# A change to a kernel

A Trainium2 kernel in raw Bass. Each change is traced through the code before it is run; then its result is given, and at the end why.

## The inputs

From the reference program:

~~~python
D_MODEL = 1024
BATCH = 1
SEQ = 256
DEPTH = 2
CHUNK = 64
N_A_LAYERS = DEPTH // 2
N_B_LAYERS = DEPTH - N_A_LAYERS
EPS = 1e-6
MA_HEADS = 8
MA_QK = 64
MA_V = D_MODEL // MA_HEADS
MA_CONV = 4
MA_QK_COLS = 2 * MA_HEADS * MA_QK
MA_PROJ = MA_QK_COLS + 2 * D_MODEL + 2 * MA_HEADS
SB_HEADS = 16
SB_DIM = D_MODEL // SB_HEADS
SB_BLOCK = 128
PEER_HEADS = 8
PEER_NKEYS = 128
PEER_EXPERTS = PEER_NKEYS * PEER_NKEYS
PEER_QDIM = 256
PEER_TOPK = 16
PEER_BLOCK = 128
N_EVEN = (DEPTH + 1) // 2
N_ODD = DEPTH // 2
DIFF_HEADS = 4
DIFF_QK_DIM = 64
DIFF_V_DIM = 2 * DIFF_QK_DIM
ATTN_Q_BLOCK = 128
MOBA_HEADS = 4
MOBA_HEAD_DIM = 128
MOBA_BLOCK = 256
MOBA_TOPK = 3
MOBA_Q_CHUNK = 64
DIFF_QK_W = DIFF_HEADS * 2 * DIFF_QK_DIM
DIFF_V_W = DIFF_HEADS * DIFF_V_DIM
MOBA_W = MOBA_HEADS * MOBA_HEAD_DIM
HY_IN_W = 2 * DIFF_QK_W + DIFF_V_W + 3 * MOBA_W
HY_MIX_W = DIFF_V_W + MOBA_W
GLA_HEADS = 4
GLA_K_W = D_MODEL // 2
GLA_V_W = D_MODEL
GLA_DK = GLA_K_W // GLA_HEADS
LN_EPS = 1e-5
def setup_inputs(seed=0):
    out = dict(first_inputs(seed))
    for name, value in second_inputs(seed + 1).items():
        if name != "x":
            out[name + "_2"] = value
    return out
def setup_inputs(seed=0):
    import zlib
    import numpy as np
    out = dict(_drawn_inputs(seed))
    spreads = {}
    factors = {'ada_b': 3.009,
     'norm_mix_g': 5.918,
     'norm_ffn_g': 4.028,
     'ma_hnorm_g': 7.322,
     'kv_ada_b': 8.0,
     'kv_norm_g': 7.892,
     'k_norm_g': 8.0,
     'sb_q_norm_g': 8.0,
     'diff_lambda_2': 2.998,
     'diff_subln_2': 30.19,
     'gla_b_gate_2': 8.0,
     'gla_norm_2': 26.594}
    for name, (base, spread) in spreads.items():
        noise = np.random.default_rng([zlib.crc32(name.encode()), seed]).standard_normal(out[name].shape)
        drawn = base * np.exp(spread * noise) if base else spread * noise
        out[name] = jnp.asarray(drawn.astype(out[name].dtype))
    for name, factor in factors.items():
        out[name] = (out[name] * factor).astype(out[name].dtype)
    return out
~~~

## The kernel

This version passes the check below. Parts that the changes do not touch are left out, as marked.

~~~python
import math
import numpy as np
import concourse.bass as bass
from concourse import mybir
from concourse.alu_op_type import AluOpType as ALU
from contextlib import ExitStack
D = 1024
# ... lines 8 to 14 stand in the diff
HIDE = 1e30
# ... lines 16 to 22 left out
FIRST = {}
POS, ADA_POS, KINDS, BOUNDS = [], [], [], []
for _name, _pattern, _n in SEGMENTS:
    FIRST[_name] = len(POS)
    BOUNDS.append((_pattern, len(KINDS), len(KINDS) + len(_pattern) * _n))
    for _kind in _pattern * _n:
# ... lines 29 to 38 stand in the diff
HEAD, BODY = 28, 24
# ... lines 40 to 44 left out
def slot(pos):
    return pos % RING
def full(pos):
    return 16 * (pos // RING + 1)
# ... lines 49 to 52 left out
def build(nc, io, out):
# ... lines 54 to 60 left out
    with ctx:
        def sem(name):
            return ctx.enter_context(nc.semaphore(name))
        def sbuf(name, shape, dtype=fp32):
            return ctx.enter_context(nc.sbuf_tensor(name, shape, dtype))
        ring = sbuf("weight_ring", [128, RING, D])
# ... lines 67 to 70 left out
        wsplit = sbuf("weight_split", [128, SPLITS, 2, D], fp32r)
        hTsplit = sbuf("hT_split", [128, 2, 8, T], fp32r)
        hidden = sbuf("hidden_split", [128, 3, 2, T], fp32r)
        mods = sbuf("mods", [128, ADA_ROWS, 8])
        gains = sbuf("gains", [128, len(NORMS), 8])
        ln_cols = sbuf("ln_columns", [128, 2 * len(LN_TURNS), 8])
        ROUTE, EDGE = T * 128, T * 128 + 768 + D
        with nc.sbuf_tensor("below_q_input", [128, ROUTE - 16 * T], fp32), nc.sbuf_tensor("q_input_split", [128, 2, 8, T], fp32r) as q_input:
            pass
        arena = sbuf("arena", [128, EDGE])
        ps = ctx.enter_context(nc.psum_tensor("ps", [128, 8, 512], fp32))
        edge_a, edge_b = arena[:, ROUTE:ROUTE + 768], arena[:, ROUTE + 768:EDGE]
        rows = arena[:, 0:3 * D].rearrange("p (r n) -> p r n", r=3)
        tok = arena[:, 3 * D:5 * D].rearrange("p (a n) -> p a n", a=TB)
# ... lines 85 to 87 left out
        HIGH, REST = 0, 1
# ... lines 89 to 111 left out
        after_dve = Chain(dve, "dve_step_done")
        after_act = Chain(act, "act_step_done")
        tile_full = [sem(f"tile_full{s}") for s in range(RING)]
        tiles_used = sem("tiles_used")
# ... lines 116 to 125 left out
        gate_spread = sem("gate_spread")
        gate_ready = sem("gate_ready")
        rows_in = sem("rows_in")
        x_half = sem("x_first_half_ready")
# ... lines 130 to 136 stand in the diff
        rms_bias = sem("rms_bias_ready")
# ... lines 138 to 144 stand in the diff
        turned_out = sem("turned_out")
        high_ready = sem("weight_high_ready")
        split_ready = sem("weight_split_ready")
        x_split_ready = sem("hT_split_ready")
# ... lines 149 to 155 left out
        def passes(out_, stationary, moving, start, stop):
            order = ((HIGH, HIGH), (HIGH, REST), (REST, HIGH))
            for n, (s_part, m_part) in enumerate(order):
                mm = pe.matmul(out_, stationary(s_part), moving(m_part), start=start and n == 0, stop=stop and n == 2,
                               skip_group_check=True)
            return mm
        def splits_until(eng, n):
            eng.wait_ge(split_ready, n)
        def high(n, i=0, step=1):
            d = stride(POS, n, step, 2) if not isinstance(i, int) else 0
            act.wait_ge(tile_full[slot(POS[n])], i * (16 * d // RING) + full(POS[n]))
            if n >= SPLITS:
                act.wait_ge(tiles_used, i * step + (n - SPLITS + 1))
            act.activation(wsplit[:, n % SPLITS, HIGH, :], ring[:, slot(POS[n]), :], ACT.Copy).then_inc(high_ready, 1)
# ... lines 170 to 172 left out
        def rest(eng, n, i=0, step=1):
            eng.wait_ge(high_ready, i * step + (n + 1))
            w = wsplit[:, n % SPLITS]
            eng.tensor_tensor(w[:, REST, :], ring[:, slot(POS[n]), :], w[:, HIGH, :].bitcast(fp32), ALU.subtract).then_inc(split_ready, 1)
        def rests_pool(n0, count):
            if n0:
                splits_until(pool, n0)
# ... lines 180 to 200 stand in the diff
                tile(c, None).then_inc(tiles_used, 1)
# ... lines 202 to 208 stand in the diff
                mm.then_inc(half_done, 1)
                tile(5, 1).then_inc(tiles_used, 1)
                tile(6, 1, (0,))
                tile(7, 1, (0,)).then_inc(third_done, 1)
                tile(6, 1, (1,)).then_inc(tiles_used, 1)
                tile(7, 1, (1,)).then_inc(tiles_used, 1)
        def lin_cols(n, dst, i=0, step=1, turn=None, moving=hTsplit):
            pe.wait_ge(split_ready, i * step + (n + 1))
            w = wsplit[:, n % SPLITS]
            for c in range(8):
# ... lines 219 to 236 stand in the diff
            act.activation(gate_w(HIGH), src, ACT.Copy).then_inc(gate_w_high, 1)
        def gate_w_dve(n, src):
            dve.wait_ge(gate_w_high, n + 1)
# ... lines 240 to 248 stand in the diff
        def turn_pe(n, src):
            for g in range(4):
                tb, cg = divmod(g, 2)
# ... lines 252 to 265 stand in the diff
            return v[:, 4 + 2 * m:6 + 2 * m, :]
        def turn_act(n):
            high = hTsplit[:, HIGH]
            for tb in range(TB):
                act.wait_ge(turned, 4 * n + 2 * tb + 1)
                act.activation(half_of(high, tb), ps[:, 4 + tb, :].rearrange("p (q t) -> p q t", q=4), ACT.Copy).then_inc(turned_out, 1)
            act.wait_ge(turned, 4 * n + 4)
            for m in range(2):
                act.activation(pair_of(high, m), ps[:, 6 + m, :].rearrange("p (c t) -> p c t", c=2), ACT.Copy).then_inc(turned_out, 1)
# ... lines 275 to 334 stand in the diff
        rstd = stat[:, 6:8]
# ... lines 336 to 339 left out
        def rms_act(k, n0=None):
# ... lines 341 to 346 left out
            if k == 0:
                act.wait_ge(ones_set, 3)
                square(0, 0, slice(0, D))
                square(1, 1, slice(0, D))
                root(0, 1, 0, rms_eps)
# ... lines 352 to 357 stand in the diff
            act.wait_ge(x_third, k)
            square(1, 1, slice(0, 512))
            act.wait_ge(x_ready, k)
# ... lines 361 to 384 stand in the diff
            dve.wait_ge(third_done, k + 1)
            gated_sum(1, slice(0, 512), x_third)
            dve.wait_ge(tiles_used, done_tiles)
            gated_sum(1, slice(512, D), x_ready)
            if rms is not None:
                rms_bias_dve(rms)
                rms_tok_dve(rms, 0)
                rms_tok_dve(rms, 1)
        def ln_act(k, n0=None, turn=None, normed=None, beside=None):
            def root(tb):
                act.wait_ge(ln_var, 2 * k + tb + 1)
                act.activation(std[:, tb:tb + 1], agg[:, tb, 1:2], ACT.Sqrt, bias=ln_eps).then_inc(ln_std, 1)
            sqrt_table_act()
            if turn is None:
                for tb in range(TB):
# ... lines 400 to 417 stand in the diff
            y = ps[:, bank + 2 * tb:bank + 2 * tb + 2, :].rearrange("p a b -> p (a b)")
            return dve.scalar_tensor_tensor(out=x[:, tb, columns], in0=x[:, tb, columns], scalar=ALPHA, in1=y[:, columns], op0=ALU.mult, op1=ALU.add)
        def ln_half_stats_dve(tb, half):
            return dve.bn_stats(bn[:, tb, half, :], x[:, tb, 512 * half:512 * half + 512])
        def ln_var_dve(tb):
# ... lines 423 to 455 stand in the diff
                    dve.wait_ge(turned, 4 * turn + 4)
# ... lines 457 to 468 left out
        def last_norm_dve(k, done_tiles):
            dve.wait_ge(rows_in, 16 * 2 * (k + 1))
            for tb in range(TB):
# ... lines 472 to 475 left out
                after_dve(ln_sum_dve(tb, slice(0, D)))
                after_dve(ln_half_stats_dve(tb, 0), ln_half_stats_dve(tb, 1))
# ... lines 478 to 499 stand in the diff
        def ada_dve(a, acc, i=0, rows=1, positions=ADA_POS):
            c = a % 8
            d = stride(positions, a, 8 * rows, 2) if not isinstance(i, int) else 0
            dve.wait_ge(tile_full[slot(positions[a])], i * (16 * d // RING) + full(positions[a]))
# ... lines 504 to 509 left out
        def mod_sum_pe(row, acc, bank, i=0):
# ... lines 511 to 516 left out
        def mod_out_dve(row, bank, i=0):
# ... lines 518 to 520 left out
        def scale_dve(norm):
            k, _, scale = NORMS[norm]
# ... lines 523 to 532 left out
        def gate_act(k, bank, dst):
            act.wait_ge(gate_spread, k + 1)
# ... lines 535 to 541 stand in the diff
# ... lines 542 to 563 left out
            def turn(i, first):
                for j in range(PAIRS):
                    up(j + 2, 2 + 2 * j, i, not first or j >= 1)
# ... lines 567 to 573 stand in the diff
# ... lines 574 to 577 left out
            first, second, third = ((n - 3, 2 * n - 3), (n - 2, 2 * n - 2), (n - 1, 2 * n - 1))
# ... lines 579 to 665 left out
        ml_gate = ml(D)
# ... lines 667 to 678 left out
        ML_O = FIRST["mlstm_out"]
# ... lines 680 to 880 left out
        def mlstm_dve():
# ... lines 882 to 997 left out
            rest(dve, ML_O + 6)
# ... lines 999 to 1005 stand in the diff
# ... lines 1006 to 1041 left out
            return pr_cols[:, n, t0:t1].unsqueeze(2).broadcast_to([128, t1 - t0, 128])
# ... lines 1043 to 1049 stand in the diff
            rests_pool(FIRST[f"peer{l}q"] + 3, 13)
            rests_pool(FIRST[f"up{l}"], HEAD)
        def peer_pe(l, turn):
            tq, tu, td = FIRST[f"peer{l}q"], FIRST[f"up{l}"], FIRST[f"down{l}"]
            norm_turn_pe(turn)
            pe.wait_ge(pr_par, 32 * (l + 1))
            def score(s):
# ... lines 1057 to 1059 left out
                for tb in range(TB):
# ... lines 1061 to 1067 stand in the diff
                lin_cols(tq + s, ps[:, s % 2, 0:T])
# ... lines 1069 to 1104 left out
            def down(j, i=0, start=False, stop=False, tb=None, halves=(0, 1)):
# ... lines 1106 to 1109 left out
                for b in range(TB) if tb is None else (tb,):
                    for half in halves:
                        mm = passes(ps[:, 2 * b + half, :], lambda part: hidden[:, j % 3, part, b * 128:(b + 1) * 128],
                                    lambda part: w[:, part, half * 512:(half + 1) * 512], start, stop)
                if tb != 0 and 1 in halves:
# ... lines 1115 to 1121 stand in the diff
                    if j == 120:
                        gate_spread_pe(1, 6)
            else:
                for j in range(BODY):
                    down(j, start=j == 0)
# ... lines 1127 to 1133 stand in the diff
            down(125, tb=0)
# ... lines 1135 to 1141 left out
        def peer_act(l, turn, norm, scaled):
# ... lines 1143 to 1149 stand in the diff
                    act.wait_ge(pr_topped, 16 * l + s - 1)
                act.activation(pr_s[:, s % 2], ps[:, 2 + s % 2, 0:T].rearrange("p (a n) -> p a n", a=2), ACT.Copy).then_inc(pr_s_out, 1)
# ... lines 1152 to 1222 left out
            gate_act(3 if l else 1, 6, edge_b)
# ... lines 1224 to 1230 stand in the diff
            def top16(src, spare, val, idx):
# ... lines 1232 to 1351 left out
                down_rest(j)
# ... lines 1353 to 1359 stand in the diff
        sb_gg = sb(2)
# ... lines 1361 to 1365 left out
        sb_gate = sb(D)
# ... lines 1367 to 1371 left out
        SB_T = FIRST["sb"]
# ... lines 1373 to 1375 left out
# ... lines 1376 to 1382 stand in the diff
            pool.memset(sb_f, 1.0).then_inc(sb_ones, 1)
        def sb_pe():
# ... lines 1385 to 1398 left out
            for c in range(8):
# ... lines 1400 to 1406 stand in the diff
# ... lines 1407 to 1478 left out
            lin_rows(FIRST["sb_out"], 0, None, True, split=sb_or)
# ... lines 1480 to 1486 stand in the diff
# ... lines 1487 to 1495 left out
            def q_in_place(n, v):
                k, shift, _ = NORMS["mix1"]
                return act.activation(v, v, ACT.Identity, scale=gains[:, k, n:n + 1], bias=mods[:, shift, n:n + 1])
            sqrt_table_act()
            act.wait_ge(sb_gg_r, 1)
            for c in range(8):
                act.wait_ge(tiles_used, SB_T + c + 1)
                square(c, c % 2)
                act.activation(sb_kT[:, c, :], ps[:, c % 2, 0:T], ACT.Copy).then_inc(sb_raw, 1)
# ... lines 1505 to 1519 stand in the diff
# ... lines 1520 to 1574 left out
# ... lines 1575 to 1595 stand in the diff
                after_dve(dve.reciprocal(r, r))
# ... lines 1597 to 1632 left out
# ... lines 1633 to 1639 stand in the diff
# ... lines 1640 to 1651 left out
        HY_T = FIRST["hy"]
# ... lines 1653 to 1663 left out
# ... lines 1664 to 1671 stand in the diff
                pool.dma_start(dst, src).then_inc(hy_par, 16)
# ... lines 1673 to 1786 left out
        def hy_act():
# ... lines 1788 to 1868 left out
# ... lines 1869 to 1877 stand in the diff
# ... lines 1878 to 1883 left out
            def rotated(u):
# ... lines 1885 to 1887 left out
                first = dve.tensor_tensor(hy_t[:, 0], hy_x[:, u % 2], cos, ALU.mult)
# ... lines 1889 to 1990 left out
# ... lines 1991 to 1997 stand in the diff
            else:
                pool.wait_ge(x_ready, 4)
# ... lines 2000 to 2004 left out
        def mlp_act(n, turn):
# ... lines 2006 to 2008 left out
            else:
# ... lines 2010 to 2023 stand in the diff
        gl_low = gl(T, parts=16)
# ... lines 2025 to 2039 left out
        GL_T = FIRST["gla"]
# ... lines 2041 to 2050 left out
                    pool.wait_ge(tiles_used, FIRST["mlp0"] + 6 + 6 * lvl + 3 * n)
# ... lines 2052 to 2057 left out
        def gla_pe():
            norm_turn_pe(7, x)
            pe.wait_ge(gl_par, 16 * 5)
# ... lines 2061 to 2067 stand in the diff
                    pe.wait_ge(gl_low_r, 1)
                    for h in range(4):
# ... lines 2070 to 2076 stand in the diff
# ... lines 2077 to 2160 left out
        def gla_gate_act():
            act.wait_ge(gl_par, 16 * 5)
# ... lines 2163 to 2169 stand in the diff
            after_act(act.activation(gl_l, gl_l, ACT.Exp, scale=-1.0))
            act.activation(gl_l, gl_l, ACT.Ln, bias=1.0).then_inc(gl_ln, 1)
            highs_act(GL_T + 4, 4)
            def decay(lvl):
# ... lines 2174 to 2177 left out
                second = gla_halves(lvl, gl_qd[:, lvl])[1]
                act.activation(second, second, ACT.Exp, scale=1.0 / 16).then_inc(gl_e, 1)
            def col_out(c):
                act.wait_ge(tiles_used, GL_C + c + 1)
                if c < 4:
                    dst, scale = gl_r[:, c], 1.0
# ... lines 2184 to 2249 left out
        def gla_dve():
# ... lines 2251 to 2257 stand in the diff
            for h in range(4):
# ... lines 2259 to 2380 left out
            rstd(3, 1)
# ... lines 2382 to 2388 stand in the diff
            eng.dma_start(x[:], io["x"]).then_inc(x_in, 16)
            eng.dma_start(c_col, io["c"]).then_inc(c_in, 16)
# ... lines 2391 to 2415 left out
        def _(eng):
# ... lines 2417 to 2430 left out
# ... lines 2431 to 2443 stand in the diff
        def _(eng):
            eng.wait_ge(consts_in, 32)
# ... lines 2446 to 2502 left out
    blank, full = np.zeros((128, 128), bool), np.ones((128, 128), bool)
# ... lines 2504 to 2507 left out
    done = np.where(later, f(0), f(1))
# ... lines 2509 to 2514 left out
        half = dim // 2
# ... lines 2516 to 2538 left out
    split = np.concatenate([
        col_tiles(ml[:, :D]), row_tiles(ml[:, D:2 * D]), col_tiles(ml[:, 2 * D:3 * D]), row_tiles(a["ma_w_out"][0]),
        col_tiles(a["peer_w_q"][0]), up_tiles(a["peer_u"][0]), down_tiles(a["peer_v"][0]),
        col_tiles(a["kv_w"][:, :D]), col_tiles(a["sb_w_q"][0]), row_tiles(a["kv_w"][:, D:]), row_tiles(a["sb_w_out"][0]),
        col_tiles(a["peer_w_q"][1]), up_tiles(a["peer_u"][1]), down_tiles(a["peer_v"][1]),
        hy_cols[[0, 4, 8, 12]], row_tiles(np.concatenate([hy[:, D:D + 512], hy[:, 2 * D + 512:]], 1)), hy_cols[[1, 5, 9, 13, 2, 6, 10, 14, 3, 7, 11, 15]],
# ... lines 2545 to 2572 left out
def kernel(**inputs):
# ... lines 2574 to 2580 stand in the diff
    r = run_bass_kernel_spmd(nc, [{"in_" + k: v for k, v in arrays.items()}], core_ids=[0])
    return r.results[0]["out"]
~~~

## The check

Each version is built for the chip and then run in the instruction-level simulator with its race detector on. The run must end, and the outputs must be finite and agree with the reference within bounds. A version can fail by a data race, a semaphore race, a deadlock, NaN or inf, wrong values, a read of memory that it has not written, or a refusal by the build. The simulator fills memory that was never written with NaN and refuses most reads of bytes that still belong to an earlier tile. The race detector takes semaphore waits and drains, with what follows from them, as order. Queue order serves between TensorE's matmuls and transposes, except in the row-tile case below; on another engine it does not order a compute instruction's write after an earlier compute instruction's read, whatever the distance. It also counts as data races, when nothing orders them, two engines on one PSUM bank and 32-partition quadrant, reads included; two matmuls from different row tiles of one tiling mode into one bank and quadrant; and two Pool instructions in which different Q7 cores both read or both write the same 16 partitions, the cores being counted from each operand's start partition. A wait on an engine's compute instruction covers its earlier compute instructions. Most reads of SBUF or PSUM bytes last written under another tensor's name are refused, padding included.

## Change 1, to the kernel above

~~~diff
--- before.py
+++ after.py
@@ -8,7 +8,7 @@
 T = 256
 TB = T // 128
 RING = 4
-SPLITS = 3
+SPLITS = 4
 EPS = 1e-6
 LN_EPS = 1e-5
 ALPHA = 4.0 ** 0.25
@@ -29,10 +29,8 @@
         (POS if _kind == "s" else ADA_POS).append(len(KINDS))
         KINDS.append(_kind)
 ADA_ROWS = len(ADA_POS) // 8
-OUT_PARTS = (5, 5, 5, 4, 5, 4, 5, 5, 5)
-OUT_BASE = [sum(OUT_PARTS[:n]) for n in range(len(OUT_PARTS))]
-SPLIT_BASE = {n: sum(k for m, k in enumerate(OUT_PARTS[:n]) if m != 3) for n in range(len(OUT_PARTS)) if n != 3}
-SPLIT_WAITS = {True: {0: 2, 2: 3, 4: 4, 6: 5}, False: {0: 2, 4: 3, 6: 4}}
+TAIL = 3
+SPLIT_TURNS = (0, 1, 2, 4, 5, 6, 7, 8)
 NORMS = {"mix0": (0, 0, 1), "ffn0": (1, 3, 4), "kv": (2, 8, 9), "mix1": (3, 6, 7), "ffn1": (4, 11, 12)}
 LN_TURNS = {6: 0, 7: 1, 8: 2}
 GATE_ROW = (2, 5, 10, 13)
@@ -130,7 +128,6 @@
         x_ready = sem("x_ready")
         x_affine = sem("x_affine_ready")
         x_third = sem("x_third_quarter_ready")
-        unit_first = sem("unit_first_quarter_ready")
         unit_third = sem("unit_third_quarter_ready")
         half_done = sem("first_half_rows_done")
         third_done = sem("third_quarter_rows_done")
@@ -138,7 +135,6 @@
         rms_std = sem("rms_std_ready")
         ln_var = sem("ln_var_ready")
         ln_std = sem("ln_std_ready")
-        ln_rstd = sem("ln_first_rstd_ready")
         squares_ready = sem("squares_ready")
         src_ready = sem("src_ready")
         turned = sem("turned")
@@ -180,21 +176,22 @@
             for n in range(n0, n0 + count):
                 rest(pool, n)
         def chunk_split(turn, c):
-            if turn is not None:
-                waits = SPLIT_WAITS[OUT_PARTS[turn] == 5]
-                if c in waits:
-                    pe.wait_ge(x_split_ready, SPLIT_BASE[turn] + waits[c])
-        def lin_rows(n0, bank, turn=None, tail=False, split=None, split0=0, between=None, rows_of=lambda part, c: hTsplit[:, part, c, :]):
+            waits = {0: 2, 4: 3, 6: 4} if turn == 5 else {0: 1, 2: 2, 4: 3, 6: 4}
+            if turn is not None and c in waits:
+                pe.wait_ge(x_split_ready, 4 * SPLIT_TURNS.index(turn) + waits[c])
+        def lin_rows(n0, bank, turn=None, tail=False, split=None, split0=0, between=None, bank_free=None, rows_of=lambda part, c: hTsplit[:, part, c, :]):
             def tile(c, tb, halves=(0, 1)):
                 if tb in (None, 0):
                     pe.wait_ge(split_ready, n0 + c + 1)
                 w = wsplit[:, (n0 + c) % SPLITS]
                 for b in range(TB) if tb is None else (tb,):
+                    if c == 0 and b == 1 and bank_free is not None:
+                        pe.wait_ge(*bank_free)
                     for half in halves:
                         mm = passes(ps[:, bank + 2 * b + half, :], lambda part: rows_of(part, c)[:, b * 128:(b + 1) * 128],
                                     lambda part: w[:, part, half * 512:(half + 1) * 512], c == 0, c == 7)
                 return mm
-            for c in range(8 - SPLITS if tail else 8):
+            for c in range(8 - TAIL if tail else 8):
                 chunk_split(turn, c)
                 if split is not None:
                     pe.wait_ge(split, split0 + c + 1)
@@ -202,7 +199,7 @@
                 if between is not None:
                     between(c)
             if tail:
-                for c in range(8 - SPLITS, 8):
+                for c in range(8 - TAIL, 8):
                     if split is not None:
                         pe.wait_ge(split, split0 + c + 1)
                     mm = tile(c, 0)
@@ -219,18 +216,23 @@
                 chunk_split(turn, c)
                 mm = passes(dst, lambda part: w[:, part, c * 128:(c + 1) * 128], lambda part: moving[:, part, c, :], c == 0, c == 7)
             mm.then_inc(tiles_used, 1)
-        def two_lin_cols(n, dsts, turn):
-            for chunks in (range(4), range(4, 8)):
-                for k, dst in enumerate(dsts):
-                    if chunks[0] == 0:
-                        pe.wait_ge(split_ready, n + k + 1)
-                    w = wsplit[:, (n + k) % SPLITS]
-                    for c in chunks:
-                        if k == 0:
-                            chunk_split(turn, c)
-                        mm = passes(dst, lambda part: w[:, part, c * 128:(c + 1) * 128], lambda part: hTsplit[:, part, c, :], c == 0, c == 7)
-                    if chunks[0]:
-                        mm.then_inc(tiles_used, 1)
+        def first_two_cols(n, dst, second, turn):
+            w, w2 = wsplit[:, n % SPLITS], wsplit[:, (n + 1) % SPLITS]
+            pe.wait_ge(split_ready, n + 1)
+            for c in range(8):
+                chunk_split(turn, c)
+                at = slice(c * 128, (c + 1) * 128)
+                mm = passes(dst, lambda part: w[:, part, at], lambda part: hTsplit[:, part, c, :], c == 0, c == 7)
+                if c == 7:
+                    mm.then_inc(tiles_used, 1)
+                if c == 0:
+                    pe.wait_ge(high_ready, n + 2)
+                for part in (HIGH, REST):
+                    pe.matmul(second, w2[:, HIGH, at], hTsplit[:, part, c, :], start=c == 0 and part == HIGH, stop=False, skip_group_check=True)
+            pe.wait_ge(split_ready, n + 2)
+            for c in range(8):
+                mm = pe.matmul(second, w2[:, REST, c * 128:(c + 1) * 128], hTsplit[:, HIGH, c, :], start=False, stop=c == 7, skip_group_check=True)
+            mm.then_inc(tiles_used, 1)
         def gate_w(part):
             return hidden[:, 0, part, 0:128].rearrange("p (c g) -> p c g", c=8)
         def gate_w_act(src):
@@ -240,9 +242,8 @@
             dve.tensor_tensor(gate_w(REST), src, gate_w(HIGH).bitcast(fp32), ALU.subtract).then_inc(gate_w_ready, 1)
         X_TURNS = {5: 4, 6: 5, 7: 6, 8: 7}
         def src_count(n):
-            return 4 * (n - sum(m < n for m in (3, *X_TURNS)))
-        HOLDS = {1: (14, 2, 2, 12, 2), 2: (14, 5, 2, 12, 0), 4: (14, 5, 2, 12, 0), 6: (0, 1, 8, 10, 1),
-                 7: (0, 7, 8, 10, 0), 8: (0, 6, 8, 10, 0)}
+            return 3 * (n - sum(m < n for m in (3, *X_TURNS)))
+        HOLDS = {1: (14, 2, 6, 2), 2: (14, 7, 6, 0), 4: (14, 7, 6, 0), 6: (14, 1, 8, 1), 7: (14, 7, 8, 0), 8: (14, 7, 8, 0)}
         def hold_pe(times, bank):
             for _ in range(times):
                 pe.transpose(ps[:, bank, 0:128], ident[:], ident[:])
@@ -252,14 +253,22 @@
                 if cg == 0 and n in X_TURNS:
                     pe.wait_ge(x_ready if tb else x_half, X_TURNS[n])
                 if g == 0 and n >= 1:
-                    pe.wait_ge(turned_out, OUT_BASE[n])
+                    pe.wait_ge(turned_out, 4 * n)
                 for q in range(4):
                     c = 4 * cg + q
                     bank, at = (6 + q // 2, T * (q % 2) + 128 * tb) if cg else (4 + tb, 128 * q)
                     mm = pe.transpose(ps[:, bank, at:at + 128], src[:, tb, c * 128:(c + 1) * 128], ident[:])
                 mm.then_inc(turned, 1)
-        def turned_half(tb):
-            return ps[:, 4 + 2 * tb, :].rearrange("p (q t) -> p q t", q=4)
+        def turned_chunk(c):
+            b = 4 + 2 * (c // 4)
+            return ps[:, b:b + 2, 128 * (c % 4):128 * (c % 4) + 128]
+        def turned_pair(m):
+            b = 4 + 2 * (m // 2)
+            return ps[:, b:b + 2, T * (m % 2):T * (m % 2) + T].rearrange("p b (c t) -> p c b t", c=2)
+        def by_token_half(v):
+            return v.rearrange("p (b t) -> p b t", b=TB)
+        def two_chunks(v, m):
+            return v[:, 2 * m:2 * m + 2, :]
         def half_of(v, tb):
             return v[:, 0:4, tb * 128:(tb + 1) * 128]
         def pair_of(v, m):
@@ -275,60 +284,46 @@
         def turn_rest_dve(n):
             high, low = (hTsplit[:, k] for k in (HIGH, REST))
             for tb in range(TB):
-                dve.wait_ge(turned_out, OUT_BASE[n] + tb + 1)
+                dve.wait_ge(turned_out, 4 * n + tb + 1)
                 dve.tensor_tensor(half_of(low, tb), ps[:, 4 + tb, :].rearrange("p (q t) -> p q t", q=4), half_of(high, tb).bitcast(fp32), ALU.subtract).then_inc(x_split_ready, 1)
             for m in range(2):
-                dve.wait_ge(turned_out, OUT_BASE[n] + 3 + m)
+                dve.wait_ge(turned_out, 4 * n + 3 + m)
                 dve.tensor_tensor(pair_of(low, m), ps[:, 6 + m, :].rearrange("p (c t) -> p c t", c=2), pair_of(high, m).bitcast(fp32),
                                   ALU.subtract).then_inc(x_split_ready, 1)
         def norm_turn_pe(n, src=tok):
-            ahead, ahead_bank, between, behind, bank = HOLDS.get(n, (0,) * 5)
+            ahead, ahead_bank, behind, bank = HOLDS.get(n, (0,) * 4)
+            hold_pe(ahead, ahead_bank)
             for g in range(4):
-                tb, cg = divmod(g, 2)
-                if cg == 0:
-                    hold_pe(between if tb else ahead, bank if tb else ahead_bank)
+                cg, tb = divmod(g, 2)
                 if n in X_TURNS:
-                    done, k = ((unit_first, n - 5), (x_half, X_TURNS[n]), (unit_third, n - 5), (x_ready, X_TURNS[n]))[g]
+                    done, k = ((x_half, X_TURNS[n]), (unit_third, n - 5), (x_half, X_TURNS[n]), (x_ready, X_TURNS[n]))[g]
                     pe.wait_ge(done, k)
                 elif n != 3:
-                    pe.wait_ge(src_ready, src_count(n) + g + 1)
+                    pe.wait_ge(src_ready, src_count(n) + (1, 2, 1, 3)[g])
                 if g == 0 and n >= 1:
-                    pe.wait_ge(turned_out, OUT_BASE[n])
+                    pe.wait_ge(turned_out, 4 * n)
                 for q in range(4):
                     c = 4 * cg + q
                     mm = pe.transpose(ps[:, 4 + g, q * 128:(q + 1) * 128], src[:, tb, c * 128:(c + 1) * 128], ident[:])
                 mm.then_inc(turned, 1)
             hold_pe(behind, bank)
-        def half_out_act(n, tb, scale, bias, normed):
-            act.wait_ge(turned, 4 * n + 2 * tb + 1)
-            for c in range(4):
-                step = act.activation(normed[:, c, tb * 128:(tb + 1) * 128], turned_half(tb)[:, c], ACT.Identity, scale=scale[:, c:c + 1], bias=bias[:, c:c + 1])
-                if c == 3 or tb and c == 1:
-                    step.then_inc(turned_out, 1)
-        def pairs_out_act(n, scale, bias, normed):
-            act.wait_ge(turned, 4 * n + 4)
-            for c in range(4, 8):
-                step = act.activation(normed[:, c].rearrange("p (b t) -> p b t", b=2), ps[:, 5:8:2, 128 * (c - 4):128 * (c - 4) + 128], ACT.Identity,
-                                      scale=scale[:, c:c + 1], bias=bias[:, c:c + 1])
+        def affine_turn_act(n, scale, bias, normed):
+            for c in range(8):
+                if c % 4 == 0:
+                    act.wait_ge(turned, 4 * n + 2 + c // 2)
+                step = act.activation(by_token_half(normed[:, c]), turned_chunk(c), ACT.Identity, scale=scale[:, c:c + 1], bias=bias[:, c:c + 1])
                 if c % 2:
                     step.then_inc(turned_out, 1)
         def modulated_turn_act(n, norm, scaled, normed=normed_low):
             k, shift, _ = NORMS[norm]
             act.wait_ge(scale_ready, scaled)
-            for tb in range(TB):
-                half_out_act(n, tb, gains[:, k], mods[:, shift], normed)
-            pairs_out_act(n, gains[:, k], mods[:, shift], normed)
-        def part_split_dve(n, part, of, normed):
-            high, low = (of(hTsplit[:, k]) for k in (HIGH, REST))
-            dve.wait_ge(turned_out, OUT_BASE[n] + part)
-            after_dve(dve.tensor_copy(high, of(normed)))
-            dve.tensor_tensor(low, of(normed), high.bitcast(fp32), ALU.subtract).then_inc(x_split_ready, 1)
+            affine_turn_act(n, gains[:, k], mods[:, shift], normed)
         def norm_turn_dve(n, normed):
-            part_split_dve(n, 1, lambda v: half_of(v, 0), normed)
-            for m in range(2):
-                part_split_dve(n, 2 + m, lambda v: v[:, 2 * m:2 * m + 2, 128:T], normed)
-            for m in range(2):
-                part_split_dve(n, 4 + m, lambda v: pair_of(v, m), normed)
+            for m in range(4):
+                high, low = (two_chunks(hTsplit[:, k], m) for k in (HIGH, REST))
+                dve.wait_ge(turned_out, 4 * n + m + 1)
+                after_dve(dve.tensor_copy(high, two_chunks(normed, m)))
+                dve.tensor_tensor(low, two_chunks(normed, m), high.bitcast(fp32), ALU.subtract).then_inc(x_split_ready, 1)
         ss = stat[:, 10:13]
         rms_eps, ln_eps, second_bias = stat[:, 81:82], stat[:, 82:83], stat[:, 83:84]
         std = stat[:, 4:6]
@@ -352,6 +347,7 @@
                 root(1, 2, 1, rms_eps)
                 return
             high(n0)
+            high(n0 + 1)
             act.wait_ge(x_half, k)
             square(0, 0, slice(0, D))
             root(0, 1, 0, rms_eps)
@@ -361,24 +357,22 @@
             square(1, 2, slice(512, D))
             act.wait_ge(rms_bias, k)
             root(1, 3, 2, second_bias)
+            high(n0 + 2)
         def rms_bias_dve(k):
             dve.wait_ge(squares_ready, squares_count(k) + 2)
             dve.tensor_scalar(second_bias, ss[:, 1:2], 1.0 / D, EPS, ALU.mult, ALU.add).then_inc(rms_bias, 1)
-        def rms_rstd_dve(k, tb):
+        def rms_tok_dve(k, tb):
             dve.wait_ge(rms_std, 2 * k + tb + 1)
             after_dve(dve.reciprocal(rstd[:, tb:tb + 1], std[:, tb:tb + 1]))
-        def rms_tok_dve(k, tb):
-            rms_rstd_dve(k, tb)
-            if k == 0:
-                dve.tensor_scalar(tok[:, tb], x[:, tb], rstd[:, tb:tb + 1], None, ALU.mult).then_inc(src_ready, 2)
-                return
-            for columns in (slice(0, 512), slice(512, D)):
+            for columns in (slice(0, 512), slice(512, D)) if tb else (slice(0, D),):
                 dve.tensor_scalar(tok[:, tb, columns], x[:, tb, columns], rstd[:, tb:tb + 1], None, ALU.mult).then_inc(src_ready, 1)
-        def residual_dve(k, gate_k, gate, done_tiles, rms=None, bank=0):
+        def residual_dve(k, gate_k, gate, done_tiles, n0, rms=None, bank=0):
             def gated_sum(tb, columns, done):
                 y = ps[:, bank + 2 * tb:bank + 2 * tb + 2, :].rearrange("p a b -> p (a b)")
                 after_dve(dve.tensor_tensor(tok[:, tb, columns], y[:, columns], gate[:, columns], ALU.mult))
                 dve.tensor_tensor(x[:, tb, columns], x[:, tb, columns], tok[:, tb, columns], ALU.add).then_inc(done, 1)
+            splits_until(dve, n0)
+            rest(dve, n0)
             dve.wait_ge(half_done, k + 1)
             dve.wait_ge(gate_ready, gate_k + 1)
             gated_sum(0, slice(0, D), x_half)
@@ -400,18 +394,15 @@
                     root(tb)
                 return
             r = LN_TURNS[turn]
-            columns = ln_cols[:, 2 * r], ln_cols[:, 2 * r + 1]
             high(n0)
+            high(n0 + 1)
             root(0)
-            high(n0 + 1)
             high(n0 + 2)
             if beside is not None:
                 beside()
             root(1)
             act.wait_ge(mods_in, 16 * 3)
-            half_out_act(turn, 0, *columns, normed)
-            half_out_act(turn, 1, *columns, normed)
-            pairs_out_act(turn, *columns, normed)
+            affine_turn_act(turn, ln_cols[:, 2 * r], ln_cols[:, 2 * r + 1], normed)
         bn = stat[:, 16:40].rearrange("p (a b c) -> p a b c", a=2, b=2)
         agg = stat[:, 40:44].rearrange("p (a b) -> p a b", a=2)
         def ln_sum_dve(tb, columns, bank=0):
@@ -423,33 +414,29 @@
             dve.bn_aggr(agg[:, tb], bn[:, tb].rearrange("p a b -> p (a b)")).then_inc(ln_var, 1)
         def ln_rstd_dve(k, tb):
             dve.wait_ge(ln_std, 2 * k + tb + 1)
-            return dve.reciprocal(rstd[:, tb:tb + 1], std[:, tb:tb + 1])
-        def ln_unit(eng, tb, half):
-            part = x[:, tb, 512 * half:512 * half + 512]
-            return eng.tensor_scalar(part, part, agg[:, tb, 0:1], rstd[:, tb:tb + 1], ALU.subtract, ALU.mult)
-        def layer_norm_dve(k, done_tiles, bank=0):
+            after_dve(dve.reciprocal(rstd[:, tb:tb + 1], std[:, tb:tb + 1]))
+        def ln_unit_dve(tb, columns):
+            part = x[:, tb, columns]
+            return dve.tensor_scalar(part, part, agg[:, tb, 0:1], rstd[:, tb:tb + 1], ALU.subtract, ALU.mult)
+        def layer_norm_dve(k, done_tiles, n0, bank=0):
+            splits_until(dve, n0)
+            rest(dve, n0)
             dve.wait_ge(half_done, 4 + k + 1)
             after_dve(ln_sum_dve(0, slice(0, D), bank))
             after_dve(ln_half_stats_dve(0, 0), ln_half_stats_dve(0, 1))
             ln_var_dve(0)
             dve.wait_ge(third_done, 4 + k + 1)
             after_dve(ln_sum_dve(1, slice(0, 512), bank))
-            ln_rstd_dve(k, 0).then_inc(ln_rstd, 1)
             ln_half_stats_dve(1, 0)
             dve.wait_ge(tiles_used, done_tiles)
             after_dve(ln_sum_dve(1, slice(512, D), bank))
             after_dve(ln_half_stats_dve(1, 1))
             ln_var_dve(1)
-            after_dve(ln_rstd_dve(k, 1))
-            ln_unit(dve, 1, 0).then_inc(unit_third, 1)
-            ln_unit(dve, 1, 1).then_inc(x_ready, 1)
-        def layer_norm_pool(k, n0):
-            pool.wait_ge(ln_rstd, k + 1)
-            ln_unit(pool, 0, 0).then_inc(unit_first, 1)
-            ln_unit(pool, 0, 1).then_inc(x_half, 1)
-            splits_until(pool, n0)
-            rest(pool, n0)
-            rest(pool, n0 + 1)
+            ln_rstd_dve(k, 0)
+            ln_unit_dve(0, slice(0, D)).then_inc(x_half, 1)
+            ln_rstd_dve(k, 1)
+            ln_unit_dve(1, slice(0, 512)).then_inc(unit_third, 1)
+            ln_unit_dve(1, slice(512, D)).then_inc(x_ready, 1)
         def affine_steps_dve(k, turn):
             def times(tb):
                 if tb == 0:
@@ -478,22 +465,12 @@
                 ln_var_dve(tb)
                 dve.wait_ge(ln_var, 2 * k + tb + 1)
                 after_dve(dve.scalar_tensor_tensor(out=x[:, tb], in0=x[:, tb], scalar=agg[:, tb, 0:1], in1=rows[:, 0], op0=ALU.subtract, op1=ALU.mult))
-                after_dve(ln_rstd_dve(k, tb))
+                ln_rstd_dve(k, tb)
                 dve.scalar_tensor_tensor(out=x[:, tb], in0=x[:, tb], scalar=rstd[:, tb:tb + 1], in1=rows[:, 1],
                                          op0=ALU.mult, op1=ALU.add).then_inc(x_ready if tb else x_half, 1)
-        def third_rest_dve(n0):
-            splits_until(dve, n0 + 2)
-            rest(dve, n0 + 2)
-        def first_rests_pool(n0):
-            splits_until(pool, n0)
-            rest(pool, n0)
-            pool.wait_ge(tiles_used, n0 + 1 - SPLITS + 1)
-            pool.wait_ge(tile_full[slot(POS[n0 + 1])], full(POS[n0 + 1]))
-            pool.tensor_copy(wsplit[:, (n0 + 1) % SPLITS, HIGH, :], ring[:, slot(POS[n0 + 1]), :]).then_inc(high_ready, 1)
-            rest(pool, n0 + 1)
-        def third_high_act(n0):
-            act.wait_ge(high_ready, n0 + 2)
-            high(n0 + 2)
+        def rests_dve(n0):
+            for n in (n0 + 1, n0 + 2):
+                rest(dve, n)
         c_col = stat[:, 64:72]
         silu_c = stat[:, 72:80]
         ones_col = stat[:, 80:81]
@@ -535,7 +512,7 @@
             act.activation(dst, ps[:, bank:bank + 2, :].rearrange("p a b -> p (a b)"), ACT.Copy).then_inc(gate_ready, 1)
         PAIRS = 6
         def up_bank(j):
-            return ps[:, 3 if j == 1 else 4 + j % 3, 0:T]
+            return ps[:, 2 + j if j < 2 else 4 + j % 3, 0:T]
         def split_wait(n0, p, i):
             pe.wait_ge(split_ready, i * (2 * PAIRS) + (n0 + p + 1))
         def dense_pe(n0, n, jbefore, turn_n):
@@ -567,7 +544,7 @@
                     if first and j == 0:
                         pe.wait_ge(activated_ready, jbefore + 2)
                     down(j, 3 + 2 * j, i, first and j == 0, False)
-            two_lin_cols(n0, (up_bank(0), up_bank(1)), turn_n)
+            first_two_cols(n0, up_bank(0), up_bank(1), turn_n)
             turn(0, True)
             with pe.Fori(1, (n - 2) // PAIRS - 1) as i:
                 turn(i, False)
@@ -999,7 +976,7 @@
             mod_out_dve(4, 3)
             scale_dve("ffn0")
             rest(dve, ML_O + 7)
-            residual_dve(0, 0, ml_gate, ML_O + 8, 1, bank=4)
+            residual_dve(0, 0, ml_gate, ML_O + 8, FIRST["peer0q"], 1, bank=4)
         pr = Place(start=EARLY * T, end=ROUTE)
         pr_sk, pr_iota16 = pr(2, 128), pr(16)
         pr_q, pr_s, pr_s2 = pr(2, T), pr(2, TB, 128), pr(TB, 128)
@@ -1043,7 +1020,6 @@
         def iotas(n):
             return iota[:].unsqueeze(1).broadcast_to([128, n, 128])
         def peer_pool(l):
-            first_rests_pool(FIRST[f"peer{l}q"])
             pool.wait_ge(x_ready, 2 * l + 1)
             pool.dma_start(pr_sk, io["sub_keys"][l]).then_inc(pr_par, 16)
             pool.dma_start(pr_iota16, io["iota"][:, 0:16]).then_inc(pr_par, 16)
@@ -1061,7 +1037,7 @@
                     mm = pe.matmul(ps[:, 2 + s % 2, tb * 128:(tb + 1) * 128], pr_q[:, s % 2, tb * 128:(tb + 1) * 128],
                                    pr_sk[:, s % 2, :], start=True, stop=True)
                 mm.then_inc(pr_scored, 1)
-            two_lin_cols(tq, (ps[:, 0, 0:T], ps[:, 1, 0:T]), turn)
+            first_two_cols(tq, ps[:, 0, 0:T], ps[:, 1, 0:T], turn)
             score(0)
             for s in range(2, 16):
                 pe.wait_ge(pr_q_out, 16 * l + s - 1)
@@ -1115,7 +1091,7 @@
                     mm.then_inc(tiles_used, 1)
                 return mm
             if l == 0:
-                for j in range(128 - SPLITS):
+                for j in range(128 - TAIL):
                     down(j, start=j == 0)
                     if j % 16 == 15 and j < 112:
                         mod_sum_pe(6 + j // 16, edge_b, 4)
@@ -1127,7 +1103,7 @@
                 with pe.Fori(1, 5) as i:
                     for k in range(BODY):
                         down(k, i)
-                for j in range(5 * BODY, 128 - SPLITS):
+                for j in range(5 * BODY, 128 - TAIL):
                     down(j)
                     if j == 5 * BODY + 2:
                         gate_spread_pe(3, 6)
@@ -1143,7 +1119,6 @@
             tq, tu, td = FIRST[f"peer{l}q"], FIRST[f"up{l}"], FIRST[f"down{l}"]
             rms_act(2 * l + 1, tq)
             modulated_turn_act(turn, norm, scaled)
-            third_high_act(tq)
             def scores_out(s):
                 act.wait_ge(pr_scored, 16 * l + s + 1)
                 if s >= 2:
@@ -1224,7 +1199,7 @@
         def peer_dve(l, turn):
             tq, tu, td = FIRST[f"peer{l}q"], FIRST[f"up{l}"], FIRST[f"down{l}"]
             norm_turn_dve(turn, normed_low)
-            third_rest_dve(tq)
+            rests_dve(tq)
             dve.wait_ge(pr_par, 32 * (l + 1))
             def both(f):
                 after_dve(*[f(tb) for tb in range(TB)])
@@ -1353,7 +1328,7 @@
             if l == 0:
                 for later in ("kv", "mix1", "ffn1"):
                     scale_dve(later)
-            residual_dve(2 * l + 1, 3 if l else 1, edge_b, td + 128, None if l else 2)
+            residual_dve(2 * l + 1, 3 if l else 1, edge_b, td + 128, HY_T if l else SB_T, None if l else 2)
         SB_TURNED = 6
         sb = Place()
         sb_pairs, sb_mask, sb_g = sb(130), sb(386), sb(2)
@@ -1376,7 +1351,6 @@
         def k_root(c):
             return ps[:, 6 + c % 2, 0:T]
         def sb_params_pool():
-            first_rests_pool(SB_T)
             pool.wait_ge(x_ready, 2)
             for dst, src in ((sb_pairs, io["sb_pairs"]), (sb_mask, io["sb_mask"]), (sb_g, io["sb_gains"])):
                 pool.dma_start(dst, src).then_inc(sb_par, 16)
@@ -1400,7 +1374,7 @@
                 if c >= 2:
                     pe.wait_ge(sb_raw, c - 1)
                 if c == 0:
-                    two_lin_cols(SB_T, (ps[:, 0, 0:T], ps[:, 1, 0:T]), 2)
+                    first_two_cols(SB_T, ps[:, 0, 0:T], ps[:, 1, 0:T], 2)
                     norm_turn_pe(3)
                 elif c >= 2:
                     lin_cols(SB_T + c, ps[:, c % 2, 0:T])
@@ -1480,7 +1454,6 @@
         def sb_act():
             rms_act(2, SB_T)
             modulated_turn_act(2, "kv", 3)
-            third_high_act(SB_T)
             sb_tiles = iter(range(SB_T + 3, SB_T + 27))
             def more_high():
                 high(next(sb_tiles))
@@ -1505,15 +1478,15 @@
                 more_high()
                 if c == 0:
                     act.wait_ge(scale_ready, 4)
-                    for tb in range(TB):
-                        act.wait_ge(turned, 4 * 3 + 2 * tb + 1)
-                        for n in range(4):
-                            step = q_in_place(n, turned_half(tb)[:, n])
-                        step.then_inc(turned_out, 1)
+                    act.wait_ge(turned, 4 * 3 + 2)
+                    for n in range(4):
+                        step = q_in_place(n, turned_chunk(n))
+                        if n % 2:
+                            step.then_inc(turned_out, 1)
                 elif c == 1:
                     act.wait_ge(turned, 4 * 3 + 4)
                     for n in range(4, 8):
-                        step = q_in_place(n, ps[:, 5:8:2, 128 * (n - 4):128 * (n - 4) + 128])
+                        step = q_in_place(n, turned_chunk(n))
                         if n % 2:
                             step.then_inc(turned_out, 1)
                 elif c == 2:
@@ -1575,21 +1548,17 @@
             highs_act(FIRST["sb_out"] + 3, 5)
         def sb_dve():
             norm_turn_dve(2, normed_low)
-            third_rest_dve(SB_T)
+            rests_dve(SB_T)
             dve.wait_ge(sb_par, 16 * 3)
             after_dve(dve.scalar_tensor_tensor(out=sb_gg[:, 0:1], in0=sb_g[:, 0:1], scalar=-8.0, in1=sb_g[:, 1:2], op0=ALU.mult, op1=ALU.mult))
             dve.memset(sb_gg[:, 1:2], 64 * EPS).then_inc(sb_gg_r, 1)
             def q_split(high, low, src):
                 after_dve(dve.tensor_copy(high, src))
                 dve.tensor_tensor(low, src, high.bitcast(fp32), ALU.subtract).then_inc(sb_hq, 1)
-            dve.wait_ge(turned_out, OUT_BASE[3] + 2)
-            for tb in range(TB):
-                if tb:
-                    dve.wait_ge(turned_out, OUT_BASE[3] + 4)
-                q_split(half_of(q_input[:, HIGH], tb), half_of(q_input[:, REST], tb), turned_half(tb))
-            for m in range(2):
-                by_half = [pair_of(q_input[:, part], m).rearrange("p c (b t) -> p c b t", b=TB) for part in (HIGH, REST)]
-                q_split(*by_half, ps[:, 5:8:2, T * m:T * m + T].rearrange("p b (c t) -> p c b t", c=2))
+            for m in range(4):
+                dve.wait_ge(turned_out, 4 * 3 + (2, 4)[m // 2])
+                by_half = [two_chunks(q_input[:, part], m).rearrange("p c (b t) -> p c b t", b=TB) for part in (HIGH, REST)]
+                q_split(*by_half, turned_pair(m))
             for c in range(8):
                 dve.wait_ge(sb_std_r, c + 1)
                 r = k_root(c)
@@ -1633,7 +1602,7 @@
             splits_until(dve, FIRST["sb_out"] + 3)
             for n in range(3, 8):
                 rest(dve, FIRST["sb_out"] + n)
-            residual_dve(2, 2, sb_gate, FIRST["sb_out"] + 8, 3)
+            residual_dve(2, 2, sb_gate, FIRST["sb_out"] + 8, FIRST["peer1q"], 3)
         hy = Place(2 * D)
         hy_v = hy(TB, D)
         hy_rope, hy_swap = hy(4, T), hy(2, 128)
@@ -1664,8 +1633,6 @@
         def value_bank(u):
             return {5: 2, 6: 1, 7: 0}[u] if u >= 5 else 7
         def hy_params_pool():
-            splits_until(pool, HY_T)
-            rest(pool, HY_T)
             pool.wait_ge(x_ready, 4)
             for dst, src in ((hy_rope, io["hy_rope"]), (hy_swap, io["hy_swap"]), (hy_mask, io["hy_mask"]), (hy_subln, io["diff_subln"]),
                              (hy_lam.rearrange("p a b -> p (a b)"), io["diff_lambda"].partition_broadcast(128))):
@@ -1869,9 +1836,7 @@
             ln_act(0, FIRST["mlp0"], 6, normed_tok)
         def hy_dve():
             turn_rest_dve(5)
-            splits_until(dve, HY_T + 1)
-            rest(dve, HY_T + 1)
-            rest(dve, HY_T + 2)
+            rests_dve(HY_T)
             after_dve(dve.memset(hy_dk, 0.0))
             dve.wait_ge(hy_par, 16 * 5)
             l4 = hy_lam.rearrange("p (a b) n -> p a b n", b=2)
@@ -1991,7 +1956,7 @@
             rstd(3, 1)
             scaled(3)
             out_rest(6, hy_o[:, 3])
-            layer_norm_dve(0, HY_T + 32, bank=4)
+            layer_norm_dve(0, HY_T + 32, FIRST["mlp0"], bank=4)
         def ln_pool(k, dst):
             if k:
                 pool.wait_ge(x_affine, k)
@@ -2010,14 +1975,14 @@
                 ln_act(1, GL_T, 7, gl_normed, gla_gate_act)
         def mlp_dve(n, turn):
             norm_turn_dve(turn, normed_tok)
-            third_rest_dve(FIRST[f"mlp{n}"])
+            rests_dve(FIRST[f"mlp{n}"])
             times, plus = affine_steps_dve(2 * n, turn)
             dense_dve(FIRST[f"mlp{n}"], 32, 256 + 32 * n, 32 * n, lambda j, i: activated[:, j % 3, :],
                       (None, None, lambda: times(0), lambda: plus(0), lambda: times(1), lambda: plus(1)))
             if n:
                 last_norm_dve(3, FIRST["mlp1"] + 64)
             else:
-                layer_norm_dve(1, FIRST["mlp0"] + 64)
+                layer_norm_dve(1, FIRST["mlp0"] + 64, GL_T)
         gl = Place(2 * D, EDGE)
         gl_wl, gl_wu, gl_bg = gl(8, 16), gl(512, parts=16), gl(4)
         gl_mask, gl_norm = gl(GLA_LEVELS, 128), gl(2)
@@ -2061,7 +2026,7 @@
             pe.wait_ge(gate_w_ready, 2)
             for c in range(8):
                 chunk_split(7, c)
-                mm = passes(ps[0:16, 4, 0:T], lambda part: gate_w(part)[:, c, :], lambda part: hTsplit[:, part, c, :], c == 0, c == 7)
+                mm = passes(ps[0:16, 3, 0:T], lambda part: gate_w(part)[:, c, :], lambda part: hTsplit[:, part, c, :], c == 0, c == 7)
             mm.then_inc(gl_low_d, 1)
             def gates(c):
                 if c == 0:
@@ -2070,7 +2035,7 @@
                         mm = pe.matmul(ps[:, 6 + h // 2, T * (h % 2):T * (h % 2) + T], gl_wu[:, h * 128:(h + 1) * 128], gl_low, start=True, stop=True)
                         if h % 2:
                             mm.then_inc(gl_gd, 1)
-            lin_rows(GL_T, 0, between=gates)
+            lin_rows(GL_T, 0, between=gates, bank_free=(gl_low_r, 1))
             for c in range(12):
                 if c >= 2:
                     pe.wait_ge(gl_cols, c - 1)
@@ -2163,7 +2128,7 @@
             gate_w_act(gl_wl)
         def gla_act():
             act.wait_ge(gl_low_d, 1)
-            act.activation(gl_low, ps[0:16, 4, 0:T], ACT.Copy).then_inc(gl_low_r, 1)
+            act.activation(gl_low, ps[0:16, 3, 0:T], ACT.Copy).then_inc(gl_low_r, 1)
             act.activation(stat[:, 9:10], ident[:, 0:1], ACT.Exp)
             highs_act(GL_T + 3, 1)
             act.wait_ge(gl_abs, 1)
@@ -2251,7 +2216,7 @@
             dve.wait_ge(gl_par, 16 * 5)
             gate_w_dve(1, gl_wl)
             norm_turn_dve(7, gl_normed)
-            third_rest_dve(GL_T)
+            rests_dve(GL_T)
             rest(dve, GL_T + 3)
             dve.wait_ge(gl_one_set, 1)
             g, l = gla_flat(gl_g), gla_flat(gl_l)
@@ -2382,7 +2347,7 @@
             out(3)
             out_rest(3)
             affine_dve(1, 7)
-            layer_norm_dve(2, GL_T + 32)
+            layer_norm_dve(2, GL_T + 32, FIRST["mlp1"])
         block = ctx.enter_context(nc.Block())
         @block.sync
         def _(eng):
@@ -2431,13 +2396,10 @@
             hy_params_pool()
             ln_pool(0, rows)
             rests_pool(HY_T + 27, 5)
-            layer_norm_pool(0, FIRST["mlp0"])
             ln_pool(1, rows)
             gla_zero_pool()
             gla_pool()
-            layer_norm_pool(1, GL_T)
             rests_pool(GL_T + 27, 5)
-            layer_norm_pool(2, FIRST["mlp1"])
             ln_pool(2, rows)
             ln_pool(3, rows)
         @block.tensor
@@ -2574,7 +2536,7 @@
     import concourse.bacc as bacc
     from concourse.bass_utils import run_bass_kernel_spmd
     arrays = lay_out({k: np.asarray(v) for k, v in inputs.items()})
-    nc = bacc.Bacc("TRN2", target_bir_lowering=False, num_devices=1)
+    nc = bacc.Bacc("TRN2", target_bir_lowering=False, num_devices=1, dynamic_dma_scratch_size=8192)
     io = {k: nc.dram_tensor("in_" + k, v.shape, mybir.dt.float32, kind="ExternalInput").ap() for k, v in arrays.items()}
     out = nc.dram_tensor("out", (1, T, D), mybir.dt.float32, kind="ExternalOutput").ap()
     build(nc, io, out)
~~~

### Trace

1. Hunks in order.
   - `SPLITS` 3 to 4 grows `wsplit`; `TAIL` and `SPLIT_TURNS` replace the `OUT_PARTS` tables.
   - `unit_first` and `ln_rstd` go.
   - `chunk_split` and `lin_rows` change: new counts, `bank_free`, tail length.
   - `first_two_cols` replaces `two_lin_cols`.
   - `src_count` drops to 3 per turn; `HOLDS` gets new banks.
   - `norm_turn_pe` goes chunk group first; `affine_turn_act` and `norm_turn_dve` work in four pairs.
   - `rms_act`, `residual_dve`, `ln_act` and `layer_norm_dve` take over the highs and first rest; the Pool parts go.
   - `up_bank(0)` moves from bank 4 to 2.
   - sb reads PSUM by chunk; the GLA low product moves from bank 4 to 3.
   - The DMA scratch is set to 8192.

2. Space. One split is 2*1024*4 = 8192 bytes per partition. The Trainium skill's SBUF page gives a 16 KiB descriptor carveout; setting it to 8192 returns 8192 bytes, so growth and return cancel exactly. The old layout's total cannot be formed here.

3. Transposes. With `cg, tb = divmod(g, 2)`, g = 0..3 writes banks 4, 5, 6, 7 as (cg0,tb0), (cg0,tb1), (cg1,tb0), (cg1,tb1). `turned_chunk(c)` takes banks 4 and 5 for c < 4, 6 and 7 otherwise. ACT waits `4*n + 2` at c = 0 and `4*n + 4` at c = 4, matching two groups each. The increments at odd c give four per turn, so `turned_out` before turn n is 4n. Turn 5 uses `turn_pe` and `turn_act`, whose 2 + 2 increments agree.

4. Source counts. `rms_tok_dve` increments once for tb = 0 and twice for tb = 1. PE waits (1, 2, 1, 3): group 3 needs the second half of the second block. Turn 1's residual lives in banks 4 to 7; bank 4 is rewritten after the first token block is ready, bank 5 after the DVE reads for `x_ready`, which precede source count 2. Banks 6 and 7 follow those reads too.

5. Split counts. `norm_turn_dve` increments four times; `chunk_split` waits 1, 2, 3, 4 at c = 0, 2, 4, 6. Turn 8 has index 7, base 28, and seven earlier splitting turns supply 28. Turn 3 is excluded on both sides.

6. Can the early first rest on DVE deadlock? For tile n0, `high(n0)` waits `tiles_used` at n0-3, which is c = 4 of an eight-tile `lin_rows`, before the tail. `high(n0+1)` needs n0-2, supplied by `tile(5, 1)`, which does not depend on the residual. `rest(dve, n0)` needs `high(n0)` and, through `splits_until(dve, n0)`, the earlier rests. `high(n0+2)` needs n0-1, and all eight tiles finish before the residual ends. No cycle appears.

7. `first_two_cols`. The second tile's HIGH products wait `high_ready` n+2; its REST products wait `split_ready` n+2, supplied by `rests_dve`. Destinations are different banks, so `start` at c = 0 clears only its own bank. The three products per chunk are all present, and REST of `hTsplit` is covered by `chunk_split`.

8. Dense banks. Does `up_bank(0)` in bank 2 collide with the down sums in banks 0 to 3? The first down waits `activated_ready` at `jbefore + 2`, after both early products were taken. up(2) uses bank 6, whose transposes were evacuated before `x_split_ready` reached its last count. up(3) and up(4) use banks 4 and 5.

9. GLA low product in bank 3. `lin_rows` reaches banks 2 and 3 at b = 1; `bank_free=(gl_low_r, 1)` makes PE wait for ACT's read just there. Banks 0 and 1 are untouched by that read.

10. Holds. Turn 2 changes from `(14, 5, 2, 12, 0)` to `(14, 7, 6, 0)`, so `hold_pe(14, 7)` writes `ps[:, 7, 0:128]` before any wait inside `norm_turn_pe`. What else uses bank 7 then? In the first peer, `gate_spread_pe(1, 6)` runs at j = 120, and `gate_act(1, 6, edge_b)` reads `ps[:, bank:bank + 2, :]`, banks 6 and 7, on ACT, then increments `gate_ready`.

11. Does anything order that ACT read before the PE hold? `gate_act` is the last statement of `peer_act`, so down-tile highs issued in that function precede it, and PE's `split_ready` waits for those tiles do not cover it. The next ACT work with an increment is `high(SB_T)`; PE waits on its split only in `first_two_cols`, after the hold. `gate_ready` is awaited by DVE in `residual_dve`, and PE learns of it through `src_ready`, but `norm_turn_pe` waits `src_ready` inside the g loop, after `hold_pe(ahead, ahead_bank)`. The old ahead bank, 5, lay outside the gate's two banks. The PE tail after `down(125, tb=0)` and the opening of `sb_pe` are left out; a wait there could order it, but no printed line does. The Trainium skill's PSUM page says a TensorE write and a ScalarE read in one bank and quadrant collide, whatever the columns.

12. Remaining holds. Turn 1 stays in bank 2. Turn 4 also moves to bank 7; its gate's bank is left out. Turns 7 and 8 hold in bank 7 after the dense and GLA output: the dense up products use banks 4 to 6, and GLA's bank 6 and 7 gate values were used long before; GLA's later uses of bank 7 are left out. Turn 6 holds in bank 1 while the sums sit in banks 4 to 7.

13. sb turn 3. ACT rewrites PSUM chunks in place with two increments per half. DVE waits 14 for pairs 0 and 1, 16 for pairs 2 and 3, so both engines are not in one bank together. `turned_pair(m)` picks the same chunks as `two_chunks`.

14. Weighing. Counts, slots and the other moved banks close. The one printed access without an order is the turn 2 hold in bank 7 against the ACT gate read of banks 6 and 7; a left-out wait could still close it. The forecast is a data race on that PSUM bank.

Verdict before the run: it fails with a data race (chance of passing: 38 in 100).

### Result

The version failed with a data race.

~~~text
PsumBankConflict: PSUM bank conflict (core 0): PE WRITE(ps) and the earlier Activation READ(ps) both use PSUM bank 7, partitions 0-31, and nothing orders them: the earlier instruction is Activation instruction #1030 and engine PE is only synchronized with Activation instructions through #1029.
Prior Instruction I-21309 : ACT Activation wait:S[gate_spread]>=2 out=[dt.float32@arena_set+33536:[[34560, 128], [1, 1024]]] in=[dt.float32@ps_set+3072:[[4096, 128], [1, 1024]], 0, 1, 0] func=ActivationFunctionType.Copy  update:S[gate_ready]++1
Current Instruction I-9223 :  PE Matmult out=[dt.float32@ps_set+3584:[[4096, 128], [1, 128]]] in=[dt.float32@ident_set:[[128, 128], [1, 128]], dt.float32@ident_set:[[128, 128], [1, 128]]] start_tensor_calc=True stop_tensor_calc=True is_transpose=True tile_size=(128, 128) tile_position=(0, 0) 
~~~

## Trying a fix

Steps 10 and 11 found this fault. Activation #1030 is `gate_act(1, 6, edge_b)` reading banks 6 and 7; PE is synchronized only through #1029 when `hold_pe(14, 7)` of turn 2 writes bank 7. Bank 5 lies outside that read. Turn 4 received the same new bank, so it returns too.

~~~diff
--- before.py
+++ after.py
@@ -244,5 +244,5 @@
         def src_count(n):
             return 3 * (n - sum(m < n for m in (3, *X_TURNS)))
-        HOLDS = {1: (14, 2, 6, 2), 2: (14, 7, 6, 0), 4: (14, 7, 6, 0), 6: (14, 1, 8, 1), 7: (14, 7, 8, 0), 8: (14, 7, 8, 0)}
+        HOLDS = {1: (14, 2, 6, 2), 2: (14, 5, 6, 0), 4: (14, 5, 6, 0), 6: (14, 1, 8, 1), 7: (14, 7, 8, 0), 8: (14, 7, 8, 0)}
         def hold_pe(times, bank):
             for _ in range(times):
~~~

The ahead holds of turns 2 and 4 return to bank 5, where the passing version had them at the same point of the PE stream, for turn 2 clear of the gate's banks 6 and 7. No count, wait or space total moves. The risk is a second fault that the first one hid: the run stopped early, and the longer ahead holds of turns 6, 7 and 8 follow left-out code. The printed counts close, which favours a pass. Chance of passing: 73 in 100.

The patched version passed the check.

The two runs bear out that turn 2's ahead hold must stay out of the gate's pair of banks as long as no wait puts it after the gate read; the patched version was not run on a chip. The patch cures the fault without adding a wait. It gives up only the move of two ahead holds to bank 7. Turn 4's entry was changed in the same patch and never tested alone, so it is not proven faulty.

## Why change 1 failed

The deciding rule is the check's, and the Trainium skill's PSUM page agrees: a TensorE write and a ScalarE read in one bank and quadrant collide on the chip. On the chip the copied gate values could be wrong; it was not run there.

Before the change the ahead hold wrote bank 5, outside the gate's pair. The real transposes into that pair come after the `src_ready` wait, hence after `gate_ready`.

The trace in hindsight. The forecast before the first run was right. Step 11 decided it, with step 10 giving the pair. Its doubt about left-out lines is settled by "only synchronized with Activation instructions through #1029".

Step 12 is false in "the dense up products use banks 4 to 6": `up_bank` gives `2 + j if j < 2`, so the first two use banks 2 and 3, as step 8 partly says. Its GLA gate values rested on left-out lines.

Turn 4 in bank 7 stays open: the patched version moves turns 2 and 4 together, and turn 4's gate bank is not printed. The patched version keeps the bank 7 holds of turns 7 and 8, so the check accepts those.

To carry over. When a filler PE write is moved to another PSUM bank or ahead of its waits, list every other engine that uses that bank and quadrant around that point. Check that the filler writes are ordered after each such engine's last access before them, and that its next access is ordered after the filler writes.
